# A change to a kernel

A Trainium2 kernel in raw Bass. Each change is traced through the code before it is run; then its result is given, and at the end why.

## The inputs

From the reference program:

~~~python
D_MODEL = 1024
BATCH = 1
SEQ = 512
DEPTH = 1
DEC_BATCH = 1
DEC_SEQ = 64
PAST_LEN = 128
CHUNK = 64
H_M = 4
HD_M = 128
D_M = H_M * HD_M
CONV_W = 4
H_FOX = 8
HD_FOX = 64
D_FOX = H_FOX * HD_FOX
FOX_BLOCK = 128
H_MEM = 4
HD_MEM = 128
D_MEM = H_MEM * HD_MEM
N_MEM = 256
N_BRANCH = 3
SPLIT_SIZES = (D_M, D_M, D_M, D_M, H_M, H_M, D_FOX, D_FOX, D_FOX, H_FOX, D_MEM, N_BRANCH * D_MODEL)
N_IN = 4 * D_M + 2 * H_M + 3 * D_FOX + H_FOX + D_MEM + N_BRANCH * D_MODEL
PEER_HEADS = 8
PEER_DQ = 256
N_KEYS = 128
N_EXPERTS = N_KEYS * N_KEYS
PEER_TOPK = 16
PEER_BLOCK = 256
EPS = 1e-6
kernel_name = 'hybrid_mlstm_fox_peer_stream'
~~~

The reference program's inputs, by name, type and shape:

~~~text
x_prompt: float32 [1, 512, 1024]
x_sample: float32 [1, 64, 1024]
mem_prompt: float32 [1, 256, 1024]
cache_fox_k: float32 [1, 1, 128, 8, 64]
cache_fox_v: float32 [1, 1, 128, 8, 64]
cache_fox_lf: float32 [1, 1, 128, 8]
state_mlstm_c: float32 [1, 1, 4, 128, 128]
state_mlstm_n: float32 [1, 1, 4, 128]
state_mlstm_m: float32 [1, 1, 4]
state_conv: float32 [1, 1, 3, 1024]
cache_mem_k: float32 [1, 1, 256, 4, 128]
cache_mem_v: float32 [1, 1, 256, 4, 128]
norm_mix: float32 [1, 1024]
w_in: float32 [1, 1024, 7184]
conv_w: float32 [1, 4, 1024]
conv_b: float32 [1, 1024]
b_m_i: float32 [1, 4]
b_m_f: float32 [1, 4]
norm_m_head: float32 [1, 512]
b_fox_f: float32 [1, 8]
norm_mem: float32 [1, 1024]
w_mem_kv: float32 [1, 1024, 1024]
w_up_m: float32 [1, 512, 1024]
w_up_f: float32 [1, 512, 1024]
w_up_c: float32 [1, 512, 1024]
w_out: float32 [1, 1024, 1024]
norm_ffn: float32 [1, 1024]
peer_wq: float32 [1, 1024, 2048]
peer_keys: float32 [1, 8, 2, 128, 128]
peer_u: float32 [1, 16384, 1024]
peer_v: float32 [1, 16384, 1024]
norm_final: float32 [1024]
~~~

## The kernel

This version passes the check below. Parts that the changes do not touch are left out, as marked.

~~~python
from contextlib import ExitStack
import concourse.bass as bass
from concourse import mybir
F32 = mybir.dt.float32
BF16 = mybir.dt.bfloat16
U32 = mybir.dt.uint32
ALU = mybir.AluOpType
ACT = mybir.ActivationFunctionType
AX = mybir.AxisListType
P = 128
D = 1024
KT = D // P
TP, TS = 512, 64
T = TP + TS
HALF = T // 2
NTT = 5
NMEM = 256
PAST = 128
HM, HF, HC = 4, 8, 4
# ... lines 20 to 22 left out
NPH = 8
NKEY = 128
TOPK = 16
NHC = NPH * 2
NCH = 128
GRP = 4
NG = NCH // GRP
# ... lines 30 to 39 left out
N_PROJ, N_GATE = 16, N_JP * 2 * NB
# ... lines 41 to 43 left out
U_PEER = U_WQ + NHC
U_V = U_PEER + NCH
RAW, RING = 4, 8
MQ, MK, FQ, FK, CQ, MO = 0, 4, 8, 12, 16, 20
FILL_SLOTS = [MO + k for k in range(4)] + [FQ + k for k in range(12)]
PRE_TILES = 4
FV_BANKS = {2: 0, 3: 1, 0: 4, 1: 5}
# ... lines 51 to 54 left out
LEAD = 6
GATE_SLOTS = 8
C_MIX, C_FFN, C_FIN, C_MEM, C_HEAD, C_CW, C_CB, C_ZB, C_IB = 0, 8, 16, 24, 32, 36, 68, 76, 77
N_PAR = 78
NSP = P
TD = T - NSP
NST = TOPK * NPH
NX = 16
TDX = TD - NX
XHALF = NX
N_XG = P // 2 // NX
RG = 6
NFT = 4
HP = P // 2
LH = NPH // 2
BODY = RING
# ... lines 71 to 81 stand in the diff
DVE_FIRST = 4
NBK = 6
LOADS_X = 100
X_DOT, X_GELU, X_COMB = 4, 64, 72
FIRST_W = {5: (0,), 6: (1,), 7: (2, 3)}
# ... lines 87 to 92 left out
def extras_before(c, first):
    return min(max((c - first + 1) // 2, 0), NX)
# ... lines 95 to 100 left out
def attention_items():
    items = [("fox", 2 * hp + hh, qi) for hp in range(HF // 2) for qi in range(NTT) for hh in range(2)]
    return items + [("mem", h, qi) for h in range(HC) for qi in range(NTT)]
# ... lines 104 to 111 left out
def out_index(i):
    nf = HF * NTT
    return i // 2 if i < nf else nf // 2 + i - nf
def norms_before(t):
# ... lines 116 to 119 left out
    h, first = (t - PRE_TILES) // 3, (t - PRE_TILES) % 3 == 0
    return max(h - 1, 0) if first else h
# ... lines 122 to 125 left out
def gate_pieces(i):
    n, first, total = (HF + HC) * NTT, 6 * N_PROJ + LEAD, 6 * N_GATE - LEAD
    return range(first + total * i // n, first + total * (i + 1) // n)
def gate_halves(i):
    return [p // 3 for p in gate_pieces(i) if p % 3 == 2]
def row_chunk(s):
# ... lines 132 to 142 left out
    during = N_STEP * DOTS_TWO // 2
    if d < during:
        return J_G * BODY + 2 + d * 2 * BODY // (DOTS_TWO * G_BODY)
# ... lines 146 to 150 left out
def program(nc, a, o):
    ctx = ExitStack()
    with ctx:
# ... lines 154 to 165 left out
        def sem(name):
            return ctx.enter_context(nc.semaphore(name))
        ps = ctx.enter_context(nc.psum_tensor("ps", [P, 8, 512], F32))
        xT = sb("xT", [P, KT, T], F32)
# ... lines 170 to 175 left out
        par = sb("par", [P, N_PAR], F32)
        ones = sb("ones", [P, P], F32)
        ident = sb("ident", [P, P], F32)
# ... lines 179 to 187 left out
        rx = sb("rx", [P, 2, NTT], F32)
        tails = sb("tails", [P, 2, KT, 3], F32)
        tot = sb("tot", [P, 2, NTT], F32)
        rT = sb("rT", [P, 2, NFT + 1], F32)
        ARENA = used[0]
# ... lines 193 to 201 left out
        mv = sb("mv", [P, NTT, 512], F32)
        fv = sb("fv", [P, NTT, 512], F32)
# ... lines 204 to 226 left out
        cS = sb("cS", [P, NTT, HM], F32)
# ... lines 228 to 245 left out
        GSB = P * TBLK * 4
# ... lines 247 to 276 left out
        hot1 = sb("hot1", [P, 2, GT // 2, P, 2], BF16)
        hot2 = sb("hot2", [P, 2, GT // 2, P, 2], BF16)
        hot_hi = sb("hot_hi", [P, 2, GT // 2, P, 2], BF16)
        hot_lo = sb("hot_lo", [P, 2, GT // 2, P, 2], BF16)
# ... lines 281 to 283 left out
        rowf = sb("rowf", [P, NST], F32)
        rowi = sb("rowi", [P, NST], U32)
        dots = place("dots", causal_at, [P, NST], F32)
        acts = place("acts", identb_at, [P, NST], F32)
        share = sb("share", [P, NST], F32)
        wsp = sb("wsp", [P, NST], F32)
        hb = sb("hb", [P, 2, TD], F32)
# ... lines 291 to 297 left out
        sel = sb("sel", [P, NX], F32)
        assert used[0] <= nc.sbuf_usable_end, used[0] - nc.sbuf_usable_end
        used[0] = LATE
        W_hi = sb("W_hi", [P, RING, TD], BF16)
        W_lo = sb("W_lo", [P, RING, TD], BF16)
        Gb = [sb("Gb0", [P, NBK, GRP, TBLK], F32)]
        Hb = [sb("Hb0", [P, GRP, TD], F32)]
        wb = sb("wb", [P, 2, TD], F32)
        assert used[0] <= HOT_END
        fin_y = place("fin_y", ARENA, [P, KT, T], F32)
        fin_sq = place("fin_sq", ARENA + GSB, [P, KT, T], F32)
        used[0] = ACT_HI
        Gb.append(sb("Gb1", [P, NBK, GRP, TBLK], F32))
        Hb.append(sb("Hb1", [P, GRP, TD], F32))
        accS = sb("accS", [P, D], F32)
        assert used[0] <= ACT_HI + 2 * KT * T * 2
        gd = nc.dram_tensor("gd", (NBK, P, NCH, TBLK), F32, kind="Internal").ap()
        hd = nc.dram_tensor("hd", (NG, P, GRP, TD), F32, kind="Internal").ap()
        gz = nc.dram_tensor("gz", (N_GATE, P, T), F32, kind="Internal").ap()
        raw_loaded = [sem(f"raw_loaded{i}") for i in range(RAW)]
        hi_ready, lo_ready, unit_used = sem("hi_ready"), sem("lo_ready"), sem("unit_used")
# ... lines 319 to 321 left out
        n_sq, n_add, n_ssq, n_rms, n_inv = sem("n_sq"), sem("n_add"), sem("n_ssq"), sem("n_rms"), sem("n_inv")
        n_scaled, n_hi, n_lo = sem("n_scaled"), sem("n_hi"), sem("n_lo")
# ... lines 324 to 349 left out
        v_ready, acc_done = sem("v_ready"), sem("acc_done")
        half_kept, tok_turned, rows_known = sem("half_kept"), sem("tok_turned"), sem("rows_known")
        rows_in = [sem(f"rows_in{i}") for i in range(RG)]
        dot_done, acts_done, wsp_done = sem("dot_done"), sem("acts_done"), sem("wsp_done")
        comb_done, sp_ready = sem("comb_done"), sem("sp_ready")
        r2_spread, r2_kept, xr_ready, h_scaled, h_hi, h_lo = (
            sem("r2_spread"), sem("r2_kept"), sem("xr_ready"), sem("h_scaled"), sem("h_hi"), sem("h_lo"))
        x_hi, x_lo, r0_spread, r0_kept = sem("x_hi"), sem("x_lo"), sem("r0_spread"), sem("r0_kept")
# ... lines 358 to 364 stand in the diff
        def _(sp):
            def load(src, slot, first, need):
                if not first:
                    sp.wait_ge(lo_ready, need)
                sp.dma_start(raw[:, slot, :], src).then_inc(raw_loaded[slot], 16)
            sp.dma_start(par[:, :], a["par"]).then_inc(par_in, 16)
            sp.wait_ge(x_in[2], 16)
            for n in range(2, RAW):
                load(a["units"][n], n, True, 0)
            sp.dma_start(mem_x[:, :, :], a["memT"]).then_inc(mem_in, 16)
            with sp.Fori(1, U_PEER // RAW) as i:
# ... lines 376 to 379 left out
            with sp.Fori(0, NCH // RAW) as i:
                for k in range(RAW):
                    load(a["u_units"][i * RAW + k], (U_PEER + k) % RAW, False, i * RAW + (U_PEER + k - RAW + 1))
            for k in range(GRP):
                load(a["v_units"][k], (U_V + k) % RAW, False, U_V + k - RAW + 1)
            def load_gh(g, pg, need):
                if need is not None:
                    sp.wait_ge(w_mul, need)
                sp.dma_start(Gb[pg][:, :, :, :].rearrange("e b c t -> e b (c t)"),
                             gd[:, :, bass.ds(g * GRP, GRP), :].rearrange("b e c t -> e b (c t)")).then_inc(gh_in[pg], 16)
                sp.dma_start(Hb[pg][:, :, :].rearrange("e c t -> e (c t)"),
                             hd[bass.ds(g, 1)].rearrange("o e c t -> (o e) (c t)")).then_inc(gh_in[pg], 16)
            def load_group(g, pg):
                load_gh(g, pg, (g - 1) * GRP)
                for k in range(GRP):
                    load(a["v_units"][g * GRP + k], (U_V + k) % RAW, False, g * GRP + (U_V + k - RAW + 1))
            for b in range(2):
                sp.wait_ge(b_written[b], NBK // 2 * PIECES * 16)
            sp.wait_ge(b_evac, N_STEP)
            for b in range(2):
                sp.wait_ge(h_written[b], 8 * (NCH - 2 * GRP))
            load_gh(0, 0, None)
            for k in range(GRP, 2 * GRP):
                load(a["v_units"][k], (U_V + k) % RAW, False, U_V + k - RAW + 1)
            sp.wait_ge(unit_used, U_V)
            load_gh(1, 1, None)
            with sp.Fori(0, (NG - 4) // 2) as i:
                for b in range(2):
                    load_group(i * 2 + 2 + b, b)
            for b in range(2):
# ... lines 410 to 419 stand in the diff
            pool.memset(ident[:, :], 0.0).then_inc(filled, 1)
            pool.memset(identb[:, :], 0.0).then_inc(filled, 1)
            pool.memset(causal[:, :], 1.0).then_inc(filled, 1)
            pool.memset(maskneg[:, :], 0.0).then_inc(filled, 1)
            pool.memset(epsb[:, :], EPS).then_inc(consts, 1)
# ... lines 425 to 429 left out
            for m in (ident, identb):
# ... lines 431 to 436 left out
            def low_half(n, k):
                pool.wait_ge(hi_ready, n + 1)
                pool.tensor_tensor(w_lo[:, k % RING, :], raw[:, k % RAW, :], w_hi[:, k % RING, :],
                                   ALU.subtract).then_inc(lo_ready, 1)
            def scaled_row(k):
                pool.wait_ge(r2_kept, 1)
                pool.tensor_tensor(proj[:, 8 + k, :], xT[:, k, :], wk[:, 1, :], ALU.mult).then_inc(xr_ready, 1)
            def scaled_low(k):
                pool.wait_ge(h_hi, k + 1)
                pool.wait_ge(h_scaled, k + 1)
                pool.tensor_tensor(act_lo[:, k, 0:TD], proj[:, 8 + k, 0:TD], act_hi[:, k, 0:TD], ALU.subtract).then_inc(h_lo, 1)
            pool.wait_ge(lo_ready, DVE_FIRST)
            pool.wait_ge(n_add, 2 * (KT - 1))
            for n in range(DVE_FIRST, RING):
                low_half(n, n)
            with pool.Fori(1, U_WQ // RING) as i:
# ... lines 453 to 461 left out
            def fetch(s, table, free=None, index=None):
                if free is not None:
                    pool.wait_ge(*free)
                pool.indirect_dma_start(out=rows[:, s % RG, :], out_offset=None, in_=table,
                                        in_offset=bass.IndirectOffsetOnAxis(ap=rowi[:, s:s + 1] if index is None else index, axis=0))\
# ... lines 467 to 473 stand in the diff
                        pool.wait_ge(rows_known, 1)
                    fetch(s, a["u_rows"], (dot_done, s - RG + 1) if s >= RG else None)
                if LOADS_X <= c < LOADS_X + 2 * N_XG:
                    half, g = divmod(c - LOADS_X, N_XG)
                    pool.wait_ge(x_known, 2)
                    at, to = half * HP + HP - NX, half * HP + g * NX
                    pool.dma_start(xin[to:to + NX, :, :], xpair[at:at + NX, :, g * NX:(g + 1) * NX]).then_inc(x_moved, 16)
            def fetch_v(n, table, index):
                fetch(NST + n, table, (comb_done, n - RG + 1) if n >= RG else (dot_done, NST + n - RG + 1), index)
            for c in range(NCH):
                fetch_v(n_main(c), v_rows, rowi[:, c:c + 1])
                i = (c - X_DOT) // 2
                if c == X_DOT + 2 * i and 0 <= i < NX:
                    if i == 0:
                        pool.wait_ge(rowx_known, 1)
                    fetch_v(n_dot(i), a["u_rows"], rowx[:, i:i + 1])
# ... lines 490 to 495 stand in the diff
                rows = slice(i * KT // 4, (i + 1) * KT // 4)
                act.dma_start(xT[:, rows, :], a["xT"][:, rows, :]).then_inc(x_in[i], 16)
                if i == 0:
                    act.dma_start(raw[:, 0, :], a["units"][0]).then_inc(raw_loaded[0], 16)
            act.dma_start(raw[:, 1, :], a["units"][1]).then_inc(raw_loaded[1], 16)
            def load_small():
# ... lines 502 to 506 left out
                act.dma_start(m0b[:, :], a["m0"].broadcast_to((P, HM))).then_inc(small_in, 16)
# ... lines 508 to 511 left out
            def square(x, sq, ready=None, tiles=range(KT)):
                for k in tiles:
                    if ready:
                        act.wait_ge(*ready(k))
                    act.activation(sq[:, k, :], x[:, k, :], ACT.Square).then_inc(n_sq, 1)
# ... lines 517 to 520 left out
            def high(i, h, hi):
                for k in range(KT):
                    act.wait_ge(n_scaled, KT * i + k + 1)
                    act.activation(hi[:, k, :], h[:, k, :], ACT.Copy).then_inc(n_hi, 1)
            def high_half(n, k, load_count=None):
                act.wait_ge(raw_loaded[k % RAW], load_count)
                act.activation(w_hi[:, k % RING, :], raw[:, k % RAW, :], ACT.Copy).then_inc(hi_ready, 1)
# ... lines 528 to 534 left out
            for k in range(KT):
                act.wait_ge(x_in[k // (KT // 4)], 16)
                act.activation(raw_hi[:, k, :], xT[:, k, :], ACT.Copy, scale=par[:, C_MIX + k:C_MIX + k + 1]).then_inc(x_hi, 1)
                if k == 1:
                    high_unit(0)
            for n in range(1, 4):
                high_unit(n)
                square(xT, mix_sq, None, range((0, 0, 3, 6)[n], (0, 3, 6, 8)[n]))
# ... lines 543 to 546 left out
            root(0, rx[:, 0, :], ps[:, 6, 0:NTT])
# ... lines 548 to 550 left out
            act.activation(wk[:, 1, :], ps[:, 6:8, :].rearrange("p a b -> p (a b)")[:, 0:T], ACT.Copy).then_inc(r0_kept, 1)
# ... lines 552 to 567 left out
            for q in range(N_MEMK):
                act.wait_ge(unit_used, U_MEMK + q + 1)
                act.activation(mkT[:, q, :], ps[:, 2 + q % 2, 0:NMEM], ACT.Copy).then_inc(memk_evac, 1)
# ... lines 571 to 577 left out
            act.activation(mvN[:, :, :], ps[:, 4:6, :], ACT.Copy).then_inc(nat_evac, 1)
# ... lines 579 to 588 left out
            for first, buf, convs in ((U_MV, mv, (3, 4)), (U_FV, fv, (5, 6, 7))):
                if buf is fv:
                    gate_rows()
                for k in range(4):
                    high_unit(first + k + RING)
                    if k < len(convs):
                        silu(convs[k])
                for t in (2, 3, 0, 1):
                    bank = 4 + t if buf is mv else FV_BANKS[t]
                    act.activation(buf[:, t, :], ps[:, bank, :], ACT.Copy).then_inc(nat_evac, 1)
                act.activation(buf[0:TS, 4, :], ps[0:TS, 2 if buf is mv else 3, :], ACT.Copy).then_inc(nat_evac, 1)
# ... lines 600 to 603 left out
            def fill_out(x):
# ... lines 605 to 619 left out
                act.activation(dst, ps[:, 6 + half, 0:HALF], ACT.Copy).then_inc(fill_evac, 1)
# ... lines 621 to 644 left out
            def head_high(h):
                act.wait_ge(nb_dve, N_NB * h + 4)
                act.activation(proj_b[:, MO + h, 0, :], proj[:, MK + h, :], ACT.Copy).then_inc(nb_hi, 1)
# ... lines 648 to 689 left out
            def copy_turned(i):
# ... lines 691 to 696 left out
                if qi < 4:
                    act.activation(dst[:, 0:nb * P], ps[:, 2 + i % 2, 0:nb * P], ACT.Copy).then_inc(a_pt, 1)
                elif kind == "mem":
                    act.activation(dst.rearrange("p (b t) -> p b t", b=4)[:, 0:2, 0:TS],
                                   ps[:, 2 + i % 2, :].rearrange("p (b t) -> p b t", b=4)[:, 0:2, 0:TS],
                                   ACT.Copy).then_inc(a_pt, 1)
                else:
                    act.activation(dst[:, 0:TS], ps[:, 2 + i % 2, 0:TS], ACT.Copy)
                    act.activation(dst[0:TS, P:P + TS], ps[0:TS, 2 + i % 2, P:P + TS], ACT.Copy).then_inc(a_pt, 1)
            def out_high(i):
# ... lines 707 to 713 left out
                act.activation(proj_b[:, slot, 0, qi * P:qi * P + n], ps[:, 4 + out_index(i) % 2, 0:n],
                               ACT.Copy).then_inc(a_oh, 1)
# ... lines 716 to 721 left out
            for i in range(len(items)):
# ... lines 723 to 738 left out
                if i == HF * NTT + 6:
                    act.wait_ge(early_out, 5 * 16)
                    act.wait_ge(a_pv, HF * NTT)
# ... lines 742 to 752 left out
            def merged_high(j):
                act.wait_ge(g_acc, merged_count(j))
                act.activation(mg_hi[:, j, :], proj[:, acc_slot(j), :], ACT.Copy).then_inc(g_mhi, 1)
# ... lines 756 to 772 left out
            def out_high(k):
                act.wait_ge(x2_ready, k + 1)
                act.activation(xg_hi[:, k, :], xT[:, k, :], ACT.Copy, scale=par[:, C_FFN + k:C_FFN + k + 1]).then_inc(n_hi, 1)
                square(xT, proj[:, 0:KT, :], None, [k])
# ... lines 777 to 783 left out
            def keep_half(q):
                at = slice(q // (NHC // 2) * HP, (q // (NHC // 2) + 1) * HP)
                act.wait_ge(s_ready, q + 1)
                act.activation(S3[at, q % (NHC // 2), :], ps[at, 5 + 2 * (q % 2), 0:NKEY], ACT.Copy).then_inc(half_kept, 1)
            for q in range(NHC):
# ... lines 789 to 792 left out
                act.activation(qr[:, q % 2, :].rearrange("p (a b) -> p a b", a=2),
                               ps[:, 2 * (q % 2):2 * (q % 2) + 2, 0:HALF], ACT.Copy).then_inc(q_evac, 1)
                if q == 1:
                    act.wait_ge(r2_spread, 1)
                    act.activation(wk[:, 1, :], ps[:, 6:8, :].rearrange("p a b -> p (a b)")[:, 0:T], ACT.Copy).then_inc(r2_kept, 1)
                high_unit(n + RING)
                k = q - 3
                if 0 <= k < KT:
                    act.wait_ge(xr_ready, k + 1)
                    g = par[:, C_FFN + k:C_FFN + k + 1]
                    act.activation(act_hi[:, k, 0:TD], proj[:, 8 + k, 0:TD], ACT.Copy, scale=g).then_inc(h_hi, 1)
                    act.wait_ge(h_hi, k + 1)
                    act.activation(proj[:, 8 + k, :], proj[:, 8 + k, :], ACT.Copy, scale=g).then_inc(h_scaled, 1)
            for q in range(NHC - 2, NHC):
                keep_half(q)
            def chunk(j, k, first=False):
                act.wait_ge(unit_used, j * BODY + (U_PEER + k + 1))
                if not (first and k < 2):
                    act.wait_ge(h_written[k % 2], j * (16 * BODY // 2) + 16 * (k // 2))
                act.activation(hb[:, k % 2, 0:TDX], ps[:, k % 2, 0:TDX], ACT.Gelu_apprx_tanh).then_inc(gelu_done, 1)
# ... lines 813 to 816 left out
            def write_piece(blk, b, piece, evacuated):
                rows = slice(piece * (NCH // PIECES), (piece + 1) * (NCH // PIECES))
# ... lines 819 to 821 left out
            def two_bodies(it, first=False, last=False):
                for b in range(2):
                    for k in range(BODY):
                        chunk(it * 2 + (J_G + b), k)
                        if first and b == 0 and k == 1:
# ... lines 827 to 833 stand in the diff
                                           ps[:, 2 + 2 * (s % 2):4 + 2 * (s % 2), :].rearrange("p a (u k) -> p (a u) k", k=P),
                                           ACT.Copy).then_inc(b_evac, 1)
                        if b == 1 and not last:
                            write_piece(it * 2, 0, k, it * (2 * G_BODY) + G_BODY)
                        if b == 0 and not first:
                            write_piece(it * 2 - 1, 1, k, it * (2 * G_BODY))
            act.wait_ge(h_scaled, KT)
            act.activation(x_rep[:, :].rearrange("p (x q t) -> p x q t", x=KT, t=NX),
                           proj[:, 8:8 + KT, TDX:TD].unsqueeze(2).broadcast_to((P, KT, P // NX, NX)), ACT.Copy).then_inc(x_kept, 1)
            act.activation(hb[:, :, TDX:TD], ident[:, 0:2 * NX].rearrange("p (a b) -> p a b", a=2), ACT.Copy)
            for k in range(BODY):
                chunk(0, k, first=True)
            act.wait_ge(x_turned, 1)
            act.activation(x_rep[:, :], ps[:, 2:4, :].rearrange("p a b -> p (a b)"), ACT.Copy).then_inc(x_kept, 1)
            with act.Fori(1, J_G - 1) as j:
# ... lines 849 to 857 left out
            two_bodies(0, first=True)
            with act.Fori(1, NBK // 2) as it:
                two_bodies(it)
            two_bodies(NBK // 2, last=True)
            def w_high(c, slot):
                act.wait_ge(w_mul, c + 1)
                act.activation(W_hi[:, slot, :], wb[:, slot % 2, :], ACT.Copy).then_inc(w_hi_done, 1)
            for k in range(BODY):
                chunk(J_END, k)
            for k in range(BODY):
                chunk(J_END + 1, k)
                if k == 3:
                    act.wait_ge(dot_done, NST)
# ... lines 871 to 875 left out
            def v_body(i):
                for k in range(RING):
                    act.wait_ge(unit_used, i * RING + (U_V - RING + k + 1))
                    high_half(None, U_V + k, i * (16 * RING // RAW) + 16 * ((U_V + k) // RAW + 1))
                    w_high(i * RING + (k - 2), (k - 2) % RING)
            with act.Fori(1, X_GELU // RING) as i:
                v_body(i)
            act.wait_ge(comb_done, n_dot(NX - 1) + 1)
            act.activation(xtab[:, 1, :], xtab[:, 0, :], ACT.Gelu_apprx_tanh).then_inc(x_acts, 1)
            with act.Fori(X_GELU // RING, NCH // RING) as i:
                v_body(i)
            for c in range(NCH - 2, NCH):
# ... lines 888 to 893 stand in the diff
                dve.wait_ge(n_rms, i + 1)
                dve.reciprocal(rs, rs).then_inc(n_inv, 1)
                dve.wait_ge(n_inv, i + 1)
                scaled(i, x, col, rs, h, hi, lo)
            def scaled(i, x, col, rs, h, hi, lo, beside=lambda k: None):
                for k in range(KT + 1):
                    beside(k)
                    if k < KT:
                        dve.scalar_tensor_tensor(out=h[:, k, :], in0=x[:, k, :], scalar=par[:, col + k:col + k + 1],
                                                 in1=rs, op0=ALU.mult, op1=ALU.mult).then_inc(n_scaled, 1)
# ... lines 904 to 906 left out
            def add_square(i, k, sq):
                dve.wait_ge(n_sq, KT * i + k + 1)
                if k > 1:
                    dve.wait_ge(n_add, (KT - 1) * i + k - 1)
                dve.tensor_tensor(sq[:, 0, :], sq[:, 0, :], sq[:, k, :], ALU.add).then_inc(n_add, 1)
            def first_low(n):
                dve.wait_ge(hi_ready, n + 1)
                dve.tensor_tensor(w_lo[:, n, :], raw[:, n, :], w_hi[:, n, :], ALU.subtract).then_inc(lo_ready, 1)
            dve.wait_ge(par_in, 16)
            for k in range(KT):
                dve.wait_ge(x_hi, k + 1)
                dve.scalar_tensor_tensor(out=raw_lo[:, k, :], in0=xT[:, k, :], scalar=par[:, C_MIX + k:C_MIX + k + 1],
# ... lines 919 to 937 left out
            scaled(0, xT, C_MIX, ps[:, 6:8, :].rearrange("p a b -> p (a b)")[:, 0:T], mix_h, act_hi, act_lo,
# ... lines 939 to 957 left out
            for c in range(KT):
                y = wk[:, 3 + c % 2, :]
                w = [par[:, C_CW + 8 * j + c:C_CW + 8 * j + c + 1] for j in range(4)]
                if c >= 2:
                    dve.wait_ge(conv_done, c - 1)
                dve.tensor_scalar(y, proj[:, c, :], w[3], par[:, C_CB + c:C_CB + c + 1], ALU.mult,
                                  ALU.add).then_inc(conv_step, 1)
                step += 1
                for j in range(1, 4):
# ... lines 967 to 969 left out
                    last = dve.scalar_tensor_tensor(out=y[:, TP:T], in0=xs[:, c, 3 - j:3 - j + TS], scalar=w[3 - j],
# ... lines 971 to 973 left out
                if c == 0:
                    dve.wait_ge(unit_used, U_SMALL + 1)
                    row(dve.tensor_scalar(two(zrow[:, :]), ps[0:40, 0:2, 0:HALF], par[0:40, C_ZB:C_ZB + 1], None,
                                          ALU.add), False)
                    row(dve.tensor_scalar(two(c_row[:, :]), ps[64:68, 0:2, 0:HALF], par[64:68, C_IB:C_IB + 1], None,
# ... lines 979 to 982 left out
            for lo_, hi_ in ((0, TP), (TP, T)):
                row(dve.tensor_tensor_scan(m_row[:, lo_:hi_], ones[0:4, 0:1].broadcast_to((4, hi_ - lo_)),
# ... lines 985 to 992 left out
            row(dve.tensor_tensor_scan(cum[32:40, 0:TP], ones[32:40, 0:1].broadcast_to((8, TP)), lsig[32:40, 0:TP],
                                       0.0, ALU.mult, ALU.add), False)
            row(dve.tensor_tensor_scan(wk[32:40, 2, 0:192], ones[32:40, 0:1].broadcast_to((8, 192)),
# ... lines 996 to 1023 left out
            def head_scale(h):
                out = proj[:, MK + h, :]
                dve.wait_ge(nb_dve, N_NB * h + 2)
                dve.scalar_tensor_tensor(out=out, in0=out, scalar=par[:, C_HEAD + h:C_HEAD + h + 1],
# ... lines 1028 to 1036 left out
            def split_cum(part):
# ... lines 1038 to 1047 left out
                if part < 2:
                    step(dve.tensor_tensor(rest, rest, work, ALU.subtract))
                    row_ = (96, 64)[part]
# ... lines 1051 to 1244 left out
            dve.tensor_copy(iota2[:, :, :], iota[:, :].unsqueeze(2).broadcast_to((P, P, 2)))
            def pairs_of(i, n, vals, idx, topf_, abf_, eq_):
# ... lines 1247 to 1249 left out
                firsts = lists[:, :, 0, :].unsqueeze(3).broadcast_to((P, n, TOPK, TOPK))
                seconds = lists[:, :, 1, :].unsqueeze(2).broadcast_to((P, n, TOPK, TOPK))
                places = abf_[:, :, :, :].rearrange("p c k h -> p c (k h)").unsqueeze(2).broadcast_to((P, 2, TOPK, size))
                ramp = iota16[:, :, 0:size].unsqueeze(1).broadcast_to((P, 2, TOPK, size))
                keys_ = topf_[:, :, :, :].rearrange("p c a h -> p (c a) h").unsqueeze(2).broadcast_to((P, 2 * TOPK, TOPK, n))
# ... lines 1255 to 1266 left out
                step2(dve.tensor_tensor(trip[:, 2, out].rearrange("p (k h) -> p h k", h=n), best[:, 0:n, :],
                                        best[:, 0:n, 0:1].broadcast_to((P, n, TOPK)), ALU.subtract))
# ... lines 1269 to 1277 left out
            dve.scalar_tensor_tensor(out=rowf[:, :], in0=trip[:, 0, 0:NST], scalar=float(NKEY), in1=trip[:, 1, 0:NST],
# ... lines 1279 to 1303 left out
            for sums3, w3 in shares:
                for i in range(w3.shape[1]):
                    ins = dve.tensor_tensor(w3[:, i, :, :], w3[:, i, :, :],
                                            sums3[:, 1, i, :].unsqueeze(2).broadcast_to(w3[:, i, :, :].shape), ALU.mult)
            ins.then_inc(soft, 1)
            dve.wait_ge(soft, 4)
            dve.tensor_copy(share[:, :], trip[:, 2, 0:NST])
# ... lines 1311 to 1313 left out
            dve.tensor_reduce(sel[:, :], ident[:, :].rearrange("p (q t) -> p t q", t=NX), AX.X, ALU.add).then_inc(x_sel, 1)
            for x in range(DOTS_WAIT):
                dot(NFT * DOTS_EARLY + x)
            for c in range(2):
                dve.wait_ge(tk_turned, c + 1)
                dve.tensor_copy(pair[:, c, 0:TD], ps[:, 2 + c, 0:TD])
            dve.wait_ge(tk_turned, 3)
            dve.tensor_copy(pair[:, 2, 0:TD], ps[:, 4, 0:TD]).then_inc(soft, 1)
            dve.wait_ge(soft, 5)
            dve.tensor_tensor(pair[:, 3, 0:TD], ps[:, 4, 0:TD], pair[:, 2, 0:TD], ALU.subtract).then_inc(paired, 1)
            dve.wait_ge(paired, 1)
            lanes = iota2[:, :, :].unsqueeze(1).broadcast_to((P, GT // 2, P, 2))
            def one_hots(s):
                c = s % 2
                def of(row):
                    cols = pair[:, row, s * GT:(s + 1) * GT]
                    return cols.rearrange("p (g u) -> p g u", u=2).unsqueeze(2).broadcast_to((P, GT // 2, P, 2))
# ... lines 1331 to 1336 left out
                dve.tensor_tensor(hot_lo[:, c, :, :, :], hot1[:, c, :, :, :], of(3), ALU.mult).then_inc(b_hot, 1)
            done = NFT * DOTS_EARLY + DOTS_WAIT
            for i in range(N_STEP):
                one_hots(i)
                for s in range(done + i * DOTS_TWO // 2, done + (i + 1) * DOTS_TWO // 2):
# ... lines 1342 to 1355 stand in the diff
            dve.wait_ge(acts_done, 1)
            dve.tensor_tensor(wsp[:, :], acts[:, :], share[:, :], ALU.mult).then_inc(wsp_done, 1)
            dve.wait_ge(wsp_done, 1)
            def row_of(n):
                if n:
                    dve.wait_ge(comb_done, n)
                at = (NST + n) % RG
                dve.wait_ge(rows_in[at], 16 * ((NST + n) // RG + 1))
                return rows[:, at, :]
            def combine(s):
# ... lines 1366 to 1369 left out
                else:
                    dve.wait_ge(unit_used, U_V)
# ... lines 1372 to 1393 left out
            for c in range(NCH):
                g, k = c // GRP, c % GRP
                if k == 0:
                    dve.wait_ge(gh_in[g % 2], 32 * (g // 2 + 1))
                if c >= 2:
                    dve.wait_ge(w_lo_done, c - 1)
                if c == 0:
                    dve.wait_ge(b_evac, N_STEP)
# ... lines 1402 to 1408 stand in the diff
                combine(c)
                i = (c - X_DOT) // 2
                if c == X_DOT + 2 * i and 0 <= i < NX:
                    x_dot(i)
                i = (c - X_COMB) // 2
                if c == X_COMB + 2 * i and 0 <= i < NX:
                    x_combine(i)
            w_low(NCH - 1)
            for d in range(KT):
                dve.wait_ge(v_ready, d + 1)
                dve.tensor_tensor(xT[:, d, 0:TDX], ps[:, d, 0:TDX], xT[:, d, 0:TDX], ALU.add).then_inc(acc_done, 1)
                if d == 3:
                    dve.wait_ge(sp_ready, 1)
                    dve.tensor_tensor(xT[:, :, TDX:TD], ps[:, 2, 0:KT * NX].rearrange("p (a b) -> p a b", a=KT),
                                      xT[:, :, TDX:TD], ALU.add).then_inc(acc_done, 1)
                    for x in range(2):
                        dve.tensor_tensor(xT[:, 4 * x:4 * x + 4, TD:T], ps[:, x, :].rearrange("p (a b) -> p a b", a=4),
                                          xT[:, 4 * x:4 * x + 4, TD:T], ALU.add).then_inc(acc_done, 1)
                for k in FIN_ADDS.get(d, ()):
                    add_square(3, k, fin_sq)
# ... lines 1429 to 1435 stand in the diff
        @block.tensor
        def _(pe):
            def sums(i, sq, out, n):
                pe.wait_ge(n_add, (KT - 1) * (i + 1))
                for half in range(len(out)):
                    last = pe.matmul(out[half], ones[:, :], sq[:, 0, half * n:(half + 1) * n], start=True, stop=True)
                last.then_inc(n_ssq, 1)
            def tile(slot, rhs_hi, rhs_lo, bank, kts=KT, width=P, c0_=0, n=HALF, halves=2, ready=None, split=n_lo, beside=()):
                for k in range(kts):
                    for at, do in beside:
                        if at == k:
# ... lines 1447 to 1450 left out
                    for w, x in ((w_hi, rhs_hi), (w_hi, rhs_lo), (w_lo, rhs_hi)):
                        for half in range(halves):
                            last = pe.matmul(ps[:, bank + half, 0:n], w[:, slot, col:col + P],
# ... lines 1454 to 1457 left out
            def natural(first, u, hi, lo, frames, banks, freed=None):
                n = first + u
                pe.wait_ge(lo_ready, n + 1)
                for i, ((f0, nf), bank) in enumerate(zip(frames, banks)):
                    if freed and u == 0 and freed[i]:
                        pe.wait_ge(nat_evac, freed[i])
                    for k2 in range(2):
                        k = 2 * u + k2
                        for x, w in ((hi, w_hi), (lo, w_hi), (hi, w_lo)):
                            last = pe.matmul(ps[0:nf, bank, :], x[:, k, f0:f0 + nf],
# ... lines 1468 to 1475 left out
            def x_sums():
                pe.wait_ge(n_add, KT - 1)
                for t, t0 in enumerate(spots):
                    last = pe.matmul(ps[:, 6, t:t + 1], mix_sq[:, 0, t0:t0 + P], ones[:, 0:1], start=True, stop=True)
                last.then_inc(n_ssq, 1)
            def x_rows():
                pe.wait_ge(n_inv, 1)
                pe.wait_ge(n_rms, 2)
                for t in range(4):
                    pe.matmul(row0[:, t * P:(t + 1) * P], rx[:, 1, t:t + 1].broadcast_to((P, P)), ident[:, :], start=True,
                              stop=True)
                pe.matmul(row0[:, TP:T], rx[TS:P, 1, 4:5].broadcast_to((P - TS, P)), ident[TS:P, TS:P], start=True,
# ... lines 1488 to 1490 left out
            def first_tile():
# ... lines 1492 to 1498 left out
                pe.wait_ge(lo_ready, 1)
# ... lines 1500 to 1505 left out
            for k in range(1, N_T):
                pe.wait_ge(lo_ready, U_T + k + 1)
# ... lines 1508 to 1512 left out
            pe.wait_ge(lo_ready, U_SMALL + 1)
# ... lines 1514 to 1517 left out
            for q in range(N_MEMK):
                pe.wait_ge(lo_ready, U_MEMK + q + 1)
# ... lines 1520 to 1532 left out
            def fill(p):
                f, part = p // 3, p % 3
                n, half = U_FILL + f // 2, f % 2
                if part == 0:
                    pe.wait_ge(lo_ready, n + 1)
# ... lines 1538 to 1548 left out
            def turn_rows():
                pe.wait_ge(row_dve, 8)
                pe.wait_ge(nat_evac, 6)
                for t in range(NTT):
                    n = P if t < 4 else TS
                    last = pe.transpose(ps[0:n, 2, 4 * t:4 * t + 4], c_row[:, t * P:t * P + n], ident[0:4, 0:4])
# ... lines 1555 to 1559 left out
            def head_sums(h):
                pe.wait_ge(nb_sq, h + 1)
                for half in range(2):
                    pe.wait_ge(fill_evac, norm_index(h) + half - 1)
                    pe.matmul(ps[:, 6 + half, 0:HALF], ones[:, :], wk[:, 4, half * HALF:(half + 1) * HALF],
# ... lines 1565 to 1571 left out
            for h in range(HM):
# ... lines 1573 to 1597 left out
                for j in range(5):
                    pe.wait_ge(m_sw, 5 * h + j + 1)
                    if j < 4:
                        sw = wk[:, j % 2, 0:TP - P * j]
                        pe.matmul(ps[:, 4, P * j:TP], mv[:, j, P * h:P * (h + 1)], sw, start=(j == 0), stop=(j == 3))
                        pe.matmul(ps[:, 5, P * j:TP], ones[:, :], sw, start=(j == 0), stop=(j == 3)).then_inc(m_acc, 1)
# ... lines 1604 to 1619 left out
                pe.transpose(ps[0:TS, 2, 0:P], kT[:, TP:T], ident[:, :]).then_inc(m_kt, 1)
# ... lines 1621 to 1630 left out
                pe.matmul(ps[:, 2, 384:385], wk[0:TS, 1, 0:P], ones[0:TS, 0:1], start=True, stop=True).then_inc(m_st, 1)
# ... lines 1632 to 1654 left out
            def att_values(i):
# ... lines 1656 to 1661 left out
                for b, (s0, ns) in enumerate(blocks):
                    last = pe.transpose(ps[0:ns, 2 + i % 2, b * P:b * P + n], wk[0:n, i % 2, s0:s0 + ns], ident[0:n, 0:n])
# ... lines 1664 to 1703 left out
            pe.wait_ge(a_ol, HF * NTT // 2 + HC * NTT)
            pe.wait_ge(fill_evac, 2 * (N_PROJ + N_GATE + HM))
            pe.wait_ge(nb_dve, N_NB * HM)
            for u in range(N_JP * NB):
                n, s0 = U_MERGE + u, branch_slot[u % NB]
                pe.wait_ge(lo_ready, n + 1)
# ... lines 1710 to 1717 left out
            for j in range(KT):
                n = U_OUT + j
                pe.wait_ge(lo_ready, n + 1)
# ... lines 1721 to 1724 left out
            def key_scores(q):
# ... lines 1726 to 1729 left out
                for t in range(NFT):
                    c0_ = (t - 1) * P if t else TD
                    pe.matmul(ps[:, 4 + 2 * (q % 2), t * P:(t + 1) * P], qr[:, q % 2, c0_:c0_ + P], keys[:, q, :],
                              start=True, stop=True)
                at = slice(q // (NHC // 2) * HP, (q // (NHC // 2) + 1) * HP)
                last = pe.matmul(ps[at, 5 + 2 * (q % 2), 0:NKEY], qr[:, q % 2, TD - HP:TD], keys[:, q, :], start=True, stop=True)
                last.then_inc(s_ready, 1)
            def token_sums():
                pe.wait_ge(n_add, (KT - 1) * 3)
                sq = proj[:, 0, :]
                for t in range(NFT):
                    c0_ = (t - 1) * P if t else TD
                    pe.matmul(ps[:, 6, t:t + 1], sq[:, c0_:c0_ + P], ones[:, 0:1], start=True, stop=True)
                for b in range(2):
                    last = pe.matmul(ps[b * HP:(b + 1) * HP, 6, NFT:NFT + 1], sq[:, TD - HP:TD], ones[:, 0:1], start=True, stop=True)
                last.then_inc(n_ssq, 1)
            def token_rows():
                pe.wait_ge(n_inv, 3)
                for t in range(1, NFT):
                    pe.matmul(ps[:, 6, (t - 1) * P:t * P], rT[:, 1, t:t + 1].broadcast_to((P, P)), ident[:, :], start=True, stop=True)
                pe.matmul(ps[:, 6, TD - HP:TD], rT[0:HP, 1, NFT:NFT + 1].broadcast_to((HP, P)), ident[0:HP, 0:HP], start=True, stop=True)
                pe.matmul(ps[:, 6, TD:TP], rT[:, 1, 0:1].broadcast_to((P, P)), ident[:, 0:TP - TD], start=True, stop=True)
                pe.matmul(ps[:, 7, 0:TS], rT[:, 1, 0:1].broadcast_to((P, P)), ident[:, TP - TD:P], start=True,
# ... lines 1753 to 1755 left out
            for q in range(NHC):
                n = U_WQ + q
                pe.wait_ge(lo_ready, n + 1)
# ... lines 1759 to 1773 left out
            def chunk(j, k, first=False):
                pe.wait_ge(lo_ready, j * BODY + (U_PEER + k + 1))
                if not (first and k < 2):
                    pe.wait_ge(gelu_done, j * BODY + (k - 1))
                tile((U_PEER + k) % RING, a_hi, a_lo, k % 2, n=TDX, halves=1).then_inc(unit_used, 1)
            def g_step(it, b, k, first=False):
                s = b * G_BODY + k - 1
                e = s % 2
                pe.wait_ge(b_hot, it * (2 * G_BODY) + (s + 1))
                if not (first and s < 2):
                    pe.wait_ge(b_evac, it * (2 * G_BODY) + (s - 1))
                for u in range(GT):
                    out = ps[:, 2 + 2 * e + u // 4, u % 4 * P:(u % 4 + 1) * P]
                    turned = hot2[:, e, u // 2, :, u % 2]
# ... lines 1788 to 1798 stand in the diff
            pe.wait_ge(tk1, 4 * NHC)
            pe.wait_ge(h_scaled, KT)
            for x in range(KT):
                last = pe.transpose(ps[:, 6 + x // 4, x % 4 * P:(x % 4 + 1) * P], proj[:, 8 + x, TD:T], ident[:, :])
            last.then_inc(tok_turned, 1)
            pe.wait_ge(x_kept, 1)
            for x in range(KT):
                last = pe.transpose(ps[:, 2 + x // 4, x % 4 * P:(x % 4 + 1) * P], x_rep[:, x * P:(x + 1) * P], ident[:, :])
            last.then_inc(x_turned, 1)
            with pe.Fori(1, J_G) as j:
# ... lines 1809 to 1811 left out
            pe.wait_ge(x_kept, 2)
            for c in range(3):
                for t in range(NFT - 1):
                    pe.transpose(ps[:, 2 + c, t * P:(t + 1) * P], trip[:, c, (t + 1) * P:(t + 2) * P], ident[:, :])
                for x in range(2):
                    at = slice(x * HP, (x + 1) * HP)
# ... lines 1818 to 1825 stand in the diff
            pe.wait_ge(b_evac, N_STEP)
            pe.wait_ge(dot_done, NST)
            pe.wait_ge(gelu_done, NCH)
            def peer_v(c, k, first=False):
                pe.wait_ge(lo_ready, c + (U_V + 1))
                pe.wait_ge(w_lo_done, c + 1)
                slot = (U_V + k) % RING
                for d in range(KT):
                    for w, x in ((w_hi, W_hi), (w_hi, W_lo), (w_lo, W_hi)):
                        ins = pe.matmul(ps[:, d, 0:TDX], w[:, slot, d * P:(d + 1) * P], x[:, k, 0:TDX],
                                        start=(first and w is w_hi and x is W_hi), stop=False)
                ins.then_inc(unit_used, 1)
            for k in range(RING):
                peer_v(k, k, first=(k == 0))
            with pe.Fori(1, NCH // RING - 1) as i:
                for k in range(RING):
                    peer_v(i * RING + k, k)
            for k in range(RING - V_LAST):
                peer_v(NCH - RING + k, k)
            pe.wait_ge(lo_ready, U_V + NCH)
            pe.wait_ge(w_lo_done, NCH)
            for d in range(KT):
                for k in range(RING - V_LAST, RING):
                    slot = (U_V + k) % RING
                    for w, x in ((w_hi, W_hi), (w_hi, W_lo), (w_lo, W_hi)):
                        ins = pe.matmul(ps[:, d, 0:TDX], w[:, slot, d * P:(d + 1) * P], x[:, k, 0:TDX], start=False,
                                        stop=(k == RING - 1 and w is w_lo))
                ins.then_inc(v_ready, 1)
                if d == 3:
                    pe.wait_ge(comb_done, NST + 2 * NX)
                    pe.wait_ge(x_sel, 1)
                    pe.wait_ge(acc_done, 3)
                    for e in range(KT):
                        pe.matmul(ps[:, 2, e * NX:(e + 1) * NX], accX[:, e * P:(e + 1) * P], sel[:, :], start=True, stop=True)
                    for e in range(KT):
# ... lines 1861 to 1878 stand in the diff
    "memv": (P, 2, 512), "cn_s": (P, HM, P + 1), "m_s": (HM, 1), "conv_s": (P, KT, 3),
}
def kernel(**x):
    import numpy as np
    import concourse.bacc as bacc
# ... lines 1884 to 1912 left out
    par = np.zeros((P, N_PAR), f32)
    for col, name in ((C_MIX, "norm_mix"), (C_FFN, "norm_ffn"), (C_FIN, "norm_final"), (C_MEM, "norm_mem")):
        par[:, col:col + KT] = channels(x[name].reshape(-1))
    par[:, C_HEAD:C_HEAD + HM] = channels(x["norm_m_head"][0])
    par[:, C_CW:C_CW + 32] = x["conv_w"][0].reshape(4, KT, P).transpose(2, 0, 1).reshape(P, 32)
    par[:, C_CB:C_CB + KT] = channels(x["conv_b"][0])
    par[0:HM, C_ZB], par[32:32 + HF, C_ZB], par[64:64 + HM, C_IB] = x["b_m_f"][0], x["b_fox_f"][0], x["b_m_i"][0]
    ins = {
        "units": units,
        "u_units": x["peer_u"][0].reshape(NCH, P, KT, P).transpose(0, 3, 2, 1).reshape(NCH, P, 1024),
        "v_units": x["peer_v"][0].reshape(NCH, P, D),
        "u_rows": x["peer_u"][0],
        "par": par,
        "xT": channels(np.concatenate([x["x_prompt"][0], x["x_sample"][0]]).T),
# ... lines 1927 to 1964 left out
~~~

## The check

Each version is built for the chip and then run in the instruction-level simulator with its race detector on. The run must end, and the outputs must be finite and agree with the reference within bounds. A version can fail by a data race, a semaphore race, a deadlock, NaN or inf, wrong values, a read of memory that it has not written, or a refusal by the build. The simulator fills memory that was never written with NaN and refuses most reads of bytes that still belong to an earlier tile.

## Change 1, to the kernel above

~~~diff
--- before.py
+++ after.py
@@ -71,11 +71,14 @@
 J_G = 6
 GT = 8
 V_LAST = 4
-FIN_ADDS = {4: (1,), 5: (2, 3), 6: (4, 5), 7: (6, 7)}
+FIN_ADDS = {4: (1,), 5: (2, 3), 6: (4, 5)}
+FIN_POOL = 2
 G_BODY = 7
 TBLK = GT * G_BODY
 NBLK = TD // TBLK
-N_STEP = TD // GT
+G_LAST = G_BODY - NX // GT
+N_STEP = TDX // GT
+N_VLOW = 4
 J_END = J_G + NBLK
 PIECES = 8
 N_TK = 16
@@ -358,7 +361,8 @@
         x_turned, x_kept, x_known, x_moved, rowx_known = (sem("x_turned"), sem("x_kept"), sem("x_known"), sem("x_moved"),
                                                           sem("rowx_known"))
         x_acts, x_sel, x_wsp = sem("x_acts"), sem("x_sel"), sem("x_wsp")
-        y_out, r_spread = sem("y_out"), sem("r_spread")
+        y_out, r_spread, p_gain, p_scaled, row_kept = (
+            sem("y_out"), sem("r_spread"), sem("p_gain"), sem("p_scaled"), sem("row_kept"))
         items = attention_items()
         block = ctx.enter_context(nc.Block())
         @block.sync
@@ -410,10 +414,15 @@
                 sp.wait_ge(h_written[b], 8 * NCH)
             for g in range(NG - 2, NG):
                 load_group(g, g % 2)
-            for k in range(0, KT, 2):
-                sp.wait_ge(n_scaled, 2 * KT + k + 2)
-                sp.dma_start(o["y"][:, k:k + 2, :], fin_y[:, k:k + 2, :]).then_inc(y_out, 16)
-            sp.wait_ge(y_out, KT // 2 * 16)
+            for k in range(KT - FIN_POOL):
+                sp.wait_ge(n_scaled, 2 * KT + k + 1)
+                sp.dma_start(o["y"][:, k:k + 1, :], fin_y[:, k:k + 1, :]).then_inc(y_out, 16)
+                if k in (2, 4):
+                    i = k // 2 - 1
+                    at = KT - FIN_POOL + i
+                    sp.wait_ge(p_scaled, i + 1)
+                    sp.dma_start(o["y"][:, at:at + 1, :], fin_y[:, at:at + 1, :]).then_inc(y_out, 16)
+            sp.wait_ge(y_out, KT * 16)
         @block.gpsimd
         def _(pool):
             pool.memset(ones[:, :], 1.0).then_inc(consts, 1)
@@ -467,7 +476,7 @@
                     .then_inc(rows_in[s % RG], 16)
             v_rows = a["v_units"].rearrange("c e d -> (c e) d")
             for c in range(NCH):
-                if c + RING < NCH:
+                if c + RING < NCH + N_VLOW:
                     low_half(U_PEER + RING + c, U_PEER + RING + c)
                 for s in [s for s in range(NST) if row_chunk(s) == c]:
                     if s == 0:
@@ -490,6 +499,13 @@
                 i = (c - X_COMB) // 2
                 if c == X_COMB + 2 * i and 0 <= i < NX:
                     fetch_v(n_comb(i), v_rows, rowx[:, i:i + 1])
+            for k in range(KT - FIN_POOL, KT):
+                pool.wait_ge(acc_done, 4 + k)
+                pool.tensor_scalar(fin_y[:, k, :], xT[:, k, :], par[:, C_FIN + k:C_FIN + k + 1], None, ALU.mult).then_inc(p_gain, 1)
+            pool.wait_ge(p_gain, FIN_POOL)
+            pool.wait_ge(row_kept, 1)
+            for k in range(KT - FIN_POOL, KT):
+                pool.tensor_tensor(fin_y[:, k, :], fin_y[:, k, :], fin_sq[:, 1, :], ALU.mult).then_inc(p_scaled, 1)
         @block.scalar
         def _(act):
             for i in range(4):
@@ -827,7 +843,7 @@
                             act.wait_ge(paired, 1)
                         if k == 1 and not first:
                             act.wait_ge(b_written[b], it * (PIECES * 16))
-                        if k:
+                        if k and not (last and b == 1 and k > G_LAST):
                             s, at = b * G_BODY + k - 1, (k - 1) * GT
                             act.wait_ge(b_prod, it * (2 * G_BODY) + (s + 1))
                             act.activation(gsb[:, b, :, at:at + GT].rearrange("p k u -> p u k"),
@@ -888,6 +904,8 @@
                 w_high(c, c % RING)
             square(xT, fin_sq, lambda k: (acc_done, 6 if k < 4 else k + 4))
             root(3, tot[:, 0, :], ps[:, 0:NTT, 0:1].rearrange("p a b -> p (a b)"))
+            act.wait_ge(r_spread, 2)
+            act.activation(fin_sq[:, 1, :], ps[:, 3:5, :].rearrange("p a b -> p (a b)")[:, 0:T], ACT.Copy).then_inc(row_kept, 1)
         @block.vector
         def _(dve):
             def norm(i, x, col, rs, h, hi, lo):
@@ -1342,14 +1360,12 @@
                     dot(s)
             def unit_low(c):
                 dve.wait_ge(hi_ready, U_V + c + 1)
-                if c == 0:
-                    dve.wait_ge(lo_ready, U_V)
+                if c == N_VLOW:
+                    dve.wait_ge(lo_ready, U_V + N_VLOW)
                 dve.tensor_tensor(w_lo[:, (U_V + c) % RING, :], raw[:, (U_V + c) % RAW, :], w_hi[:, (U_V + c) % RING, :],
                                   ALU.subtract).then_inc(lo_ready, 1)
             for s in range(done + N_STEP * DOTS_TWO // 2, NST):
                 dot(s)
-                if s in (NST - 6, NST - 3):
-                    unit_low((s - (NST - 6)) // 3)
             dve.wait_ge(b_prod, N_STEP)
             dve.wait_ge(x_moved, 2 * N_XG * 16)
             dve.tensor_copy(rowx[:, :], xin[:, 0, :]).then_inc(rowx_known, 1)
@@ -1402,7 +1418,7 @@
                 out, h = (t.rearrange("p (b t) -> p b t", b=NBLK) for t in (wb[:, c % 2, :], Hb[g % 2][:, k, :]))
                 dve.tensor_tensor(out[:, 0:NBK, :], h[:, 0:NBK, :], Gb[g % 2][:, :, k, :], ALU.mult)
                 dve.tensor_tensor(out[:, NBK:NBLK, :], h[:, NBK:NBLK, :], gsb[:, :, c, :], ALU.mult).then_inc(w_mul, 1)
-                if c + 2 < NCH:
+                if N_VLOW <= c + 2 < NCH:
                     unit_low(c + 2)
                 if c:
                     w_low(c - 1)
@@ -1429,7 +1445,7 @@
             dve.wait_ge(n_rms, 4)
             dve.reciprocal(tot[:, 1, :], tot[:, 0, :]).then_inc(n_inv, 1)
             dve.wait_ge(r_spread, 1)
-            for k in range(KT):
+            for k in range(KT - FIN_POOL):
                 dve.scalar_tensor_tensor(out=fin_y[:, k, :], in0=xT[:, k, :], scalar=par[:, C_FIN + k:C_FIN + k + 1],
                                          in1=ps[:, 5:7, :].rearrange("p a b -> p (a b)")[:, 0:T],
                                          op0=ALU.mult, op1=ALU.mult).then_inc(n_scaled, 1)
@@ -1788,11 +1804,11 @@
                     pe.matmul(out, turned, hot_hi[:, e, u // 2, :, u % 2], start=True, stop=False)
                     last = pe.matmul(out, turned, hot_lo[:, e, u // 2, :, u % 2], start=False, stop=True)
                 last.then_inc(b_prod, 1)
-            def two_bodies(it, first=False):
+            def two_bodies(it, first=False, last=False):
                 for b in range(2):
                     for k in range(BODY):
                         chunk(it * 2 + (J_G + b), k)
-                        if k:
+                        if k and not (last and b == 1 and k > G_LAST):
                             g_step(it, b, k, first)
             for k in range(BODY):
                 chunk(0, k, first=True)
@@ -1818,8 +1834,9 @@
                     last = pe.matmul(ps[at, 2 + c, TD - HP:TD], trip[at, c, NFT * P:T], ident[at, at], start=True, stop=True)
                 last.then_inc(tk_turned, 1)
             two_bodies(0, first=True)
-            with pe.Fori(1, NBLK // 2) as it:
+            with pe.Fori(1, NBLK // 2 - 1) as it:
                 two_bodies(it)
+            two_bodies(NBLK // 2 - 1, last=True)
             with pe.Fori(J_END, NCH // BODY) as j:
                 for k in range(BODY):
                     chunk(j, k)
@@ -1861,18 +1878,22 @@
                         ins = pe.transpose(ps[:, e // 4, e % 4 * P:(e % 4 + 1) * P], accS[:, e * P:(e + 1) * P], ident[:, :])
                     ins.then_inc(sp_ready, 1)
             pe.wait_ge(acc_done, 8)
-            pe.wait_ge(n_add, (KT - 1) * 4)
-            for t in range(NTT):
-                t0 = min(t * P, T - P)
-                last = pe.matmul(ps[:, t, 0:1], fin_sq[:, 0, t0:t0 + P], ones[:, 0:1], start=True, stop=True)
+            pe.wait_ge(n_add, (KT - 1) * 3 + KT - 3)
+            for k in (0, KT - 2, KT - 1):
+                if k:
+                    pe.wait_ge(n_sq, KT * 3 + k + 1)
+                for t in range(NTT):
+                    t0 = min(t * P, T - P)
+                    last = pe.matmul(ps[:, t, 0:1], fin_sq[:, k, t0:t0 + P], ones[:, 0:1], start=(k == 0), stop=(k == KT - 1))
             last.then_inc(n_ssq, 1)
-            row_ = ps[:, 5:7, :].rearrange("p a b -> p (a b)")
             pe.wait_ge(acc_done, 10)
             pe.wait_ge(n_inv, 4)
-            for t in range(4):
-                pe.matmul(row_[:, t * P:(t + 1) * P], tot[:, 1, t:t + 1].broadcast_to((P, P)), ident[:, :], start=True, stop=True)
-            pe.matmul(row_[:, TP:T], tot[TS:P, 1, 4:5].broadcast_to((P - TS, P)), ident[TS:P, TS:P], start=True,
-                      stop=True).then_inc(r_spread, 1)
+            for bank in (5, 3):
+                row_ = ps[:, bank:bank + 2, :].rearrange("p a b -> p (a b)")
+                for t in range(4):
+                    pe.matmul(row_[:, t * P:(t + 1) * P], tot[:, 1, t:t + 1].broadcast_to((P, P)), ident[:, :], start=True, stop=True)
+                pe.matmul(row_[:, TP:T], tot[TS:P, 1, 4:5].broadcast_to((P - TS, P)), ident[TS:P, TS:P], start=True,
+                          stop=True).then_inc(r_spread, 1)
 _OUTS = {
     "y": (P, KT, T), "fk": (P, 4, T), "fv_p": (P, 4, 512), "fv_s": (TS, 512), "lf_p": (8, TP), "lf_s": (8, TS),
     "cn_p": (P, HM, P + 1), "m_p": (HM, 1), "conv_p": (P, KT, 3), "memk": (P, HC, NMEM),
~~~

### Trace

1. Hunks in order.
   - Constants: `FIN_ADDS` loses `7: (6, 7)`; `FIN_POOL = 2`, `G_LAST`, `N_VLOW = 4` appear; `N_STEP` becomes `TDX // GT`.
   - Semaphores `p_gain`, `p_scaled`, `row_kept`.
   - SP: eight single-row `y` stores, two gated by `p_scaled`.
   - Pool: `low_half` for four more units; final gain and scale of rows 6 and 7 into `fin_y`.
   - ACT: two evacuations into `gsb` skipped; a copy of PSUM banks 3-4 into `fin_sq[:, 1, :]`.
   - DVE: `unit_low(0..3)` removed, the `lo_ready` wait moved to c = 4; the final loop has six rows.
   - PE: last `two_bodies` peeled with two `g_step`s skipped; sum of squares accumulated in banks 0-4 over three matmuls; the row spread twice, to banks 5-6 and 3-4.

2. Constants. TD = 576 - 128 = 448, TDX = 432, `N_STEP` = 54 (was 56), `TBLK` = 56, `NBLK` = 8, `G_LAST` = 7 - 2 = 5. `NX`, `TDX` and `TD` stand above line 71, and `G_BODY` precedes `G_LAST`, so every name is defined at use.

3. Do the step counts agree on three engines? PE runs `two_bodies(0)`, `Fori(1, 3)` and `two_bodies(3, last=True)`. Trips 0 to 2 give 14 `b_prod` each, 42. In the last, b = 0 gives 7 and b = 1 runs k = 1..5, giving 5: total 54. ACT skips under the same condition in `two_bodies(NBK // 2, last=True)`, so `b_evac` ends at 54. DVE makes `one_hots(0..53)`. The waits `b_evac, N_STEP` and `b_prod, N_STEP` ask for 54. At the last step s = 11 PE wants `b_hot` 42 + 12 = 54. All meet. The `b_written[b]` wait sits at k == 1, which is not skipped, and `chunk` still runs for all eight k.

4. The skipped part of `gsb`: block b = 1, columns 40..55, tokens 392 + 40 = 432..447. DVE still reads `gsb[:, :, c, :]` whole. Are those bytes unwritten? Trips 0 to 2 wrote all seven steps of b = 1, so they hold old finite values. `wb` columns 432..447 become meaningless, but `peer_v` reads `x[:, k, 0:TDX]` only, as does the last pair of loops. The tail goes nowhere, and the TDX:TD tokens come from `sel` and `accX`.

5. Row fetches. `during = N_STEP * DOTS_TWO // 2` shrinks, and DVE uses the same expression for the dots inside the loop and after it. `row_chunk`'s branch for later dots is left out, as is `DOTS_TWO`. Could an early fetch block Pool? For the printed branch the largest chunk is about 50 + 53 * 8 / 7 = 110, where Pool has already enabled units to chunk 117, and the g steps end at chunk 111. The branch left out cannot be settled.

6. Pool's `low_half` now runs for c < 124, n up to `U_PEER + 131` = `U_V + 3`. It waits `hi_ready, n + 1`. Who produces the high halves of `U_V..U_V+3`? `v_body` starts at i = 1, and the body of `chunk` is partly left out; the old `unit_low(0)` and `(1)` sat before the last dot, while ACT's `wait_ge(dot_done, NST)` follows `chunk(J_END + 1, 3)`. So the first high halves already had to come from `chunk(15, k)` ahead of that wait; k = 3 precedes it too. Their loads are the four SP issues `for k in range(GRP)`, before SP's `b_written` waits. Pool at c = 120..123 therefore waits on ACT work that needs no later fetch. No cycle shows.

7. Slot reuse: unit `U_V + k` uses `w_lo` slot `(U_V + k) % 8`, last read by unit `U_V - 8 + k`. `chunk(15, k)` waits `unit_used, 120 + U_PEER + k + 1`, exactly that unit, before the high half; Pool follows `hi_ready`. The slot is free.

8. Can `lo_ready` be met by a mixture? Pool increments to `U_V + 4`; DVE's first `unit_low` is at c + 2 = 4 and waits `lo_ready, U_V + N_VLOW`. From there DVE alone increments, units 4..127. The count is a chain, so SP's `U_V + k - RAW + 1` and PE's `c + (U_V + 1)` keep their meaning. The last, `U_V + NCH`, is reached at c = 125.

9. Sum of squares. DVE adds k = 1..5, so `n_add` ends at 21 + 5 = 26; PE waits 3 * 7 + 8 - 3 = 26. Squares 6 and 7 are gated by `n_sq` 31 and 32, which need `acc_done` 10 and 11. `acc_done` counts d = 0..3 as 1..4, then 5, 6, 7, then d = 4..7 as 8..11; nothing on DVE waits for PE's sum before 11. No deadlock.

10. Accumulation: three matmuls per bank, `start=(k == 0)`, with five groups open in banks 0..4. The Trainium skill, on PSUM, says a first matmul clears the bits of its own 2 KiB bank only; each group has its own bank, so none loses its partial sum. Bank 4 is free at `acc_done` 8. The single increment on the last matmul covers all, since matmuls complete in program order.

11. Second spread into banks 3-4: does ACT's `root` still read banks 0..4? PE waits `n_inv` 4, which follows `n_rms` 4, which follows the root's read. DVE then reads banks 5-6 while PE writes 3-4, and ACT reads 3-4 after `r_spread` 2: distinct banks, no collision. `acc_done` 10 frees banks 5 and 6.

12. `fin_sq[:, 1, :]` is overwritten by ACT. Its earlier reader, DVE's `add_square(3, 1)`, is covered by PE's `n_add` 26 before `r_spread`. PE reads rows 0, 6 and 7 only. Pool reads row 1 after `row_kept`. Closed.

13. Pool's new writes: k = 6 waits `acc_done` 10, k = 7 waits 11, when those `xT` rows are whole (their TDX:T parts came at 5 to 7). `fin_y` is now written before PE's d = 7 matmuls end. What else lies there? `fin_y` starts at `ARENA`; the `GSB` offset of 128 * 56 * 4 = 28672 is one block of `gsb`, which suggests `gsb` occupies it, although that placement is left out. `gsb`'s DVE readers precede `acc_done` on the same queue, and its DMA readers were waited for by `b_written`. `W_hi` begins at `LATE`, and must be disjoint from a live `gsb`.

14. Operand legality: Pool touches SBUF only, fp32, with a `[P, 1]` scalar as on DVE; PSUM is avoided through ACT's copy. Its second pass waits `p_gain` 2, so the Pool-to-Pool read is guarded.

15. Stores: k = 0..5 wait `n_scaled` 17..22; after k = 2 row 6, after k = 4 row 7, on `p_scaled` 1 and 2. Eight DMAs of 16 make 128 = `KT * 16`.

16. Weighing: every count closes. The riskiest new access is Pool's early write of `fin_y[:, 6, :]`, closed by `pool.wait_ge(acc_done, 4 + k)` as far as `gsb` owns those bytes; the unseen `row_chunk` branch is the other remainder. The forecast is a pass.

Verdict before the run: it passes the check (chance of passing: 84 in 100).

### Result

The version passed the check. It also gave the right result on a Trainium2 chip.

## Why change 1 passed

A near version failed with a data race:

~~~text
RaceCondition: Single-core race (core 0)
WRITE(xT_49) without proper synchronization with prior op READ(xT_49) which is Pool instruction #561, but this WRITE is only synchronized with Pool instructions through #399.
Prior Instruction I-2043 :  PL TensorScalarPtr out=[dt.float32@fin_y_165_set+4032:[[4608, 128], [1, 576]]] in=[dt.float32@xT_49_set+4032:[[4608, 128], [1, 576]], dt.float32@par_55_set+23:[[78, 128], [1, 1]]] op0=AluOpType.mult reverse0=False op1=AluOpType.bypass reverse1=False apply_transpose=False is_tensor_scalar_addr=False is_scalar_tensor_tensor=False is_tensor_tensor_scan=False negate_second_output=False  update:S[p_gain]++1
[cut]
~~~

From that version to this one (the hunks that bear on the fault; 2 others are left out):

~~~diff
--- before.py
+++ after.py
@@ -500,6 +500,6 @@
                 if c == X_COMB + 2 * i and 0 <= i < NX:
                     fetch_v(n_comb(i), v_rows, rowx[:, i:i + 1])
-            pool.wait_ge(acc_done, 10)
             for k in range(KT - FIN_POOL, KT):
+                pool.wait_ge(acc_done, 4 + k)
                 pool.tensor_scalar(fin_y[:, k, :], xT[:, k, :], par[:, C_FIN + k:C_FIN + k + 1], None, ALU.mult).then_inc(p_gain, 1)
             pool.wait_ge(p_gain, FIN_POOL)
~~~

The easiest place to break is Pool's early read of `xT[:, 7, :]`, added by this change. DVE rewrites columns `0:TDX` of that row in the last `v_ready` trip, and no queue orders the two engines. The increments of `acc_done` run 1 to 4 for d = 0..3, then 5, 6 and 7 for the `TDX:T` parts, then 8 to 11 for d = 4..7. Row 6 is final at 10 and row 7 at 11, which `pool.wait_ge(acc_done, 4 + k)` demands for each.

The near version waited once, `pool.wait_ge(acc_done, 10)`, before both rows. Its message names the Pool read at `xT_49_set+4032`; 4032 is 7 * 576, and the scalar `par_55_set+23` is `C_FIN` + 7, so the read is row 7. The write is not named; it is likely DVE's d = 7 add, the only printed write to row 7 after count 10. The per-row wait is the line that differs.

The rule comes from the code's own count and from the message: a read of a finished row must be ordered after the last write to its bytes, as here by a wait for that write's increment. The passing version also gave the right result on the chip.

The trace in hindsight. Step 13 decided it: "k = 6 waits `acc_done` 10, k = 7 waits 11". Step 16 cites the same line but names the `fin_y` row 6 write as riskiest; the near run shows the `xT` row 7 read.

False in step 5: "units to chunk 117"; at c = 110 `low_half` comes first and reaches `U_PEER` + 118. Also "the g steps end at chunk 111": the bodies end there, but the last `g_step` is at 48 + 56 + 5 = 109. Its "110" depends on `DOTS_TWO`, left out.

Steps 5, 6, 7 and 13 rested on left-out lines: the later `row_chunk` branch, the high halves inside ACT's `chunk`, and the placement of `gsb`. The pass settles these doubts for this program.

To carry over. When another engine starts consuming rows that a producer finishes one at a time under one counting semaphore, count every increment on it, side adds included, and check that each row's wait is at least the count of that row's last write.
